# A change to a kernel

A Trainium2 kernel in raw Bass. Each change is traced through the code before it is run; then its result is given, and at the end why.

## The inputs

From the reference program:

~~~python
D_MODEL = 2048
BATCH = 1
SEQ = 512
DEPTH = 1
DEC_BATCH = 1
DEC_SEQ = 32
PAST_LEN = 512
CHUNK = 64
RMS_EPS = 1e-6
GDN_HEADS = 8
GDN_HEAD_DIM = 128
GDN_WIDTH = GDN_HEADS * GDN_HEAD_DIM
GDN_CONV = 4
GDN_CONV_DIM = 3 * GDN_WIDTH
DIFF_HEADS = 8
DIFF_HEAD_DIM = 64
DIFF_V_DIM = 2 * DIFF_HEAD_DIM
DIFF_QK_WIDTH = DIFF_HEADS * 2 * DIFF_HEAD_DIM
DIFF_WIDTH = DIFF_HEADS * DIFF_V_DIM
ATTN_BLOCK = 128
MEM_TOKENS = 256
MEM_HEADS = 4
MEM_HEAD_DIM = D_MODEL // MEM_HEADS
PEER_HEADS = 8
PEER_N_KEYS = 128
PEER_EXPERTS = PEER_N_KEYS * PEER_N_KEYS
PEER_TOPK = 16
PEER_QUERY_DIM = 256
PEER_HALF = PEER_QUERY_DIM // 2
PEER_BLOCK = 128
IN_SIZES = (GDN_CONV_DIM, GDN_WIDTH, GDN_HEADS, GDN_HEADS, DIFF_QK_WIDTH, DIFF_QK_WIDTH, DIFF_WIDTH, D_MODEL, D_MODEL)
IN_COLS = sum(IN_SIZES)
kernel_name = 'hybrid_stream_gdn_diffattn_peer_step'
~~~

The reference program's inputs, by name, type and shape:

~~~text
x_prompt: float32 [1, 512, 2048]
x_sample: float32 [1, 32, 2048]
cache_diff_k: float32 [1, 1, 512, 8, 128]
cache_diff_v: float32 [1, 1, 512, 8, 128]
state_gdn: float32 [1, 1, 8, 128, 128]
state_conv: float32 [1, 1, 3, 3072]
cache_mem_k: float32 [1, 1, 256, 4, 512]
cache_mem_v: float32 [1, 1, 256, 4, 512]
mem_prompt: float32 [1, 256, 2048]
norm_mix_g: float32 [1, 2048]
w_in: float32 [1, 2048, 11280]
gdn_conv_w: float32 [1, 4, 3072]
gdn_a_log: float32 [1, 8]
gdn_dt_bias: float32 [1, 8]
gdn_norm_g: float32 [1, 128]
diff_lambda_q1: float32 [1, 64]
diff_lambda_k1: float32 [1, 64]
diff_lambda_q2: float32 [1, 64]
diff_lambda_k2: float32 [1, 64]
diff_subln_g: float32 [1, 128]
w_branch_a: float32 [1, 1024, 2048]
w_branch_b: float32 [1, 1024, 2048]
w_out: float32 [1, 2048, 2048]
norm_cross_g: float32 [1, 2048]
norm_mem_g: float32 [1, 2048]
w_mq: float32 [1, 2048, 2048]
w_mk: float32 [1, 2048, 2048]
w_mv: float32 [1, 2048, 2048]
w_mo: float32 [1, 2048, 2048]
norm_ffn_g: float32 [1, 2048]
peer_w_q: float32 [1, 2048, 2048]
peer_sub_keys: float32 [1, 8, 2, 128, 128]
peer_u: float32 [1, 16384, 2048]
peer_v: float32 [1, 16384, 2048]
final_norm_g: float32 [2048]
~~~

## The kernel

This version passes the check below. Parts that the changes do not touch are left out, as marked.

~~~python
from contextlib import ExitStack
import numpy as np
import concourse.bass as bass
from concourse import mybir
F32 = mybir.dt.float32
U32 = mybir.dt.uint32
ACT = mybir.ActivationFunctionType
ALU = mybir.AluOpType
AX = mybir.AxisListType
P = 128
D = 2048
KD = D // P
NP_, NS = 512, 32
NT = NP_ + NS
HN = NT // 2
MEM = 256
HEADS = 8
DH = 128
CH = 64
NCH = NP_ // CH
NPAD = NP_ + CH
LEVELS = 6
MH, MD = 4, 512
EPS = 1e-6
NKEY = 128
TOPK = 16
QT = 5
R = 4
GT = 136
LAM_INIT = 0.2
T_MV, T_MK, T_GDN, T_DIFF, T_GATE = 0, 16, 32, 64, 96
T_MERGE, T_OUT, T_MQ, T_MO, T_PQ, T_U = 104, 136, 152, 168, 184, 200
N_STREAM = T_U
CONST = {}
# ... lines 35 to 39 left out
N_CONST = _n
SMALL = {}
_n = 0
for _name, _w in [("g_mix", KD), ("g_cross", KD), ("g_mem", KD), ("g_ffn", KD), ("g_final", KD),
                  ("g_gdn", 1), ("g_diff", 1), ("dt_bias", 1), ("a_log", 1), ("lambdas", 4 * 64),
                  ("conv_w", 3 * HEADS * 4), ("conv_state", 3 * HEADS * 3)]:
    SMALL[_name] = (_n, _w)
    _n += _w
N_SMALL = _n
def program(nc, t):
    with ExitStack() as ctx:
        def sem(name):
            return ctx.enter_context(nc.semaphore(name))
        ring = ctx.enter_context(nc.sbuf_tensor("ring", [P, R, D], F32))
        H = ctx.enter_context(nc.sbuf_tensor("H", [P, KD, NT], F32))
        BIG = 2 * KD * NT
        OAB_N = HEADS * NPAD + HEADS * NT
        arena = ctx.enter_context(nc.sbuf_tensor("arena", [P, BIG + OAB_N], F32))
        TMP_N = 7680
        tmp = ctx.enter_context(nc.sbuf_tensor("tmp", [P, TMP_N], F32))
        const = ctx.enter_context(nc.sbuf_tensor("const", [P, N_CONST], F32))
        small = ctx.enter_context(nc.sbuf_tensor("small", [P, N_SMALL], F32))
        lamb = ctx.enter_context(nc.sbuf_tensor("lamb", [P, 8], F32))
        psum = ctx.enter_context(nc.psum_tensor("psum", [P, 8, 512], F32))
        def view(buf, start, *shape):
            n = int(np.prod(shape))
            v = buf[:, start:start + n]
            if len(shape) == 2:
                v = v.rearrange("p (a b) -> p a b", a=shape[0])
            if len(shape) == 3:
                v = v.rearrange("p (a b c) -> p a b c", a=shape[0], b=shape[1])
            return v, start + n
        def cst(name, rows=P):
            o, w = CONST[name]
            return const[0:rows, o:o + w]
        def sml(name):
            o, w = SMALL[name]
            return small[:, o:o + w]
# ... lines 78 to 80 left out
        acc = [psum[:, 2 * b:2 * b + 2, 0:HN] for b in range(2)]
        aux = [psum[:, 4 + 2 * b:6 + 2 * b, 0:HN] for b in range(2)]
        X, _ = view(arena, 0, KD, NT)
        M, _ = view(arena, KD * NT, KD, NT)
        QKV, qkv_end = view(arena, 0, 3 * HEADS, NPAD)
        OA, _ = view(arena, BIG, HEADS, NPAD)
        OB, _ = view(arena, BIG + HEADS * NPAD, HEADS, NT)
        OC, _ = view(arena, BIG, KD, NT)
        memT, _ = view(arena, BIG, KD, MEM)
        hmT, _ = view(arena, KD * NT, KD, MEM)
        stage = [view(tmp, 2000 + 1024 * b, 2, 512)[0] for b in range(2)]
        w_full = [sem(f"w_full{s}") for s in range(R)]
        tile_done = sem("tile_done")
        acc_free = sem("acc_free")
# ... lines 95 to 102 left out
        root, _ = view(tmp, TMP_N - 2 * HN, 2, HN)
        NORMS = ["mem", "mix", "cross", "ffn", "final"]
        def norm_halves(name):
            return [(0, MEM)] if name == "mem" else [(0, HN), (HN, HN)]
        def norm_act(act, name, src, dst):
            m = NORMS.index(name)
            for c in range(4):
                nc.scalar.activation(dst[:, 4 * c:4 * c + 4, :], src[:, 4 * c:4 * c + 4, :],
                                     ACT.Square).then_inc(sq_ready, 1)
            act.wait_ge(ss_ready, m + 1)
            halves = norm_halves(name)
            nc.scalar.activation(root[:, 0:len(halves), 0:halves[0][1]],
                                 psum[:, 4:4 + len(halves), 0:halves[0][1]],
                                 ACT.Sqrt, bias=eps, scale=1.0 / D).then_inc(root_ready, 1)
        def norm_pe(pe, name, dst):
            m = NORMS.index(name)
            for c in range(4):
                pe.wait_ge(sq_ready, 4 * m + c + 1)
                for k in range(4 * c, 4 * c + 4):
                    for b, (o, w) in enumerate(norm_halves(name)):
                        mm = nc.tensor.matmul(psum[:, 4 + b, 0:w], ones, dst[:, k, o:o + w],
                                              start=(k == 0), stop=(k == KD - 1))
            mm.then_inc(ss_ready, 1)
        def norm_dve(dve, name, src, dst, gain):
            m = NORMS.index(name)
            dve.wait_ge(root_ready, m + 1)
            halves = norm_halves(name)
            w = halves[0][1]
            rt = root[:, 0:len(halves), 0:w]
            nc.vector.reciprocal(rt, rt)
            dve.drain()
            for k in range(KD):
                mul = nc.vector.scalar_tensor_tensor(
                    out=dst[:, k, :].rearrange("p (h n) -> p h n", n=w),
                    in0=src[:, k, :].rearrange("p (h n) -> p h n", n=w),
                    scalar=gain[:, k:k + 1], in1=rt, op0=ALU.mult, op1=ALU.mult)
            mul.then_inc(norm_ready, 1)
        def freed(tile):
            return tile - 2 - T_MK + 1
        def gemm_tile(pe, tile, src):
            if isinstance(tile, tuple):
                i, per, off = tile
                full, free, k0 = i * (16 * per // R) + 16 * (off // R + 1), i * per + freed(off), off
            else:
                full, free, k0 = 16 * (tile // R + 1), freed(tile), tile
            pe.wait_ge(w_full[k0 % R], full)
            pe.wait_ge(acc_free, free)
            for k in range(KD):
                for b in range(2):
                    mm = nc.tensor.matmul(acc[k0 % 2][:, b, :], ring[:, k0 % R, k * P:(k + 1) * P],
                                          src[:, k, b * HN:(b + 1) * HN], start=(k == 0), stop=(k == KD - 1))
            mm.then_inc(tile_done, 1)
        def done(off, i=None, per=None):
            return off + 1 if i is None else i * per + (off + 1)
# ... lines 157 to 164 left out
        BG = arena[0:64, a_end:a_end + NPAD]
# ... lines 166 to 201 left out
        b8 = [psum[:, i, :] for i in range(8)]
        def hc(ap, w=CH):
            return ap.rearrange("p (h c) -> p h c", c=w)
        def two(b, rows=P):
            return psum[0:rows, b:b + 2, :].rearrange("p b (h c) -> p (b h) c", c=DH)
# ... lines 207 to 237 left out
        def hregion(start, a, b):
            return view(H[:, :, :].rearrange("p a b -> p (a b)"), start, a, b)
# ... lines 240 to 268 left out
        assert e <= TMP_N, e
        tiu = ctx.enter_context(nc.sbuf_tensor("tiu", [P, 2 * HEADS, TOPK], U32))
        selu = ctx.enter_context(nc.sbuf_tensor("selu", [P, 3, HEADS, TOPK], U32))
        pk = {n: sem("peer_" + n) for n in
              "keys_in qs s sev top gexp sl slT slTe oh g gev stored gin".split()}
        oh2, e = view(tmp, 0, 4, P)
        oh1, e = view(tmp, e, 4, P)
        oh2b, e = view(tmp, e, 4, P)
        oh1b, e = view(tmp, e, 4, P)
        OH2, OH1 = [oh2, oh2b], [oh1, oh1b]
        assert e <= 2048
        Gs, _ = view(arena, KD * NT, P, GT)
        vring, _ = view(arena, BIG, R, D)
        assert R * D <= OAB_N
        coef = [view(arena, KD * NT + b * 4 * NT, 4, NT)[0] for b in range(2)]
        gat = [view(arena, KD * NT + (2 + b) * 4 * NT, 4, NT)[0] for b in range(2)]
        hid, _ = view(tmp, 0, 2, NT)
        v_full, g_full = sem("v_full"), [sem("g_full0"), sem("g_full1")]
        hid_ready, hid_free, coef_ready, v_done = sem("hid_ready"), sem("hid_free"), sem("coef_ready"), sem("v_done")
        y_full, y_free = sem("y_full"), sem("y_free")
        y_out = sem("y_out")
        NG = NKEY // 4
        block = ctx.enter_context(nc.Block())
        @block.sync
        def _(sp):
            sp.dma_start(const[:, :], t["consts"]).then_inc(consts_in, 16)
            sp.dma_start(small[:, :], t["small"]).then_inc(consts_in, 16)
            sp.dma_start(memT, t["memT"]).then_inc(mem_in, 16)
            for k in range(R):
                sp.dma_start(ring[:, k, :], t["weights"][k]).then_inc(w_full[k], 16)
            sp.dma_start(X, t["xT"]).then_inc(x_in, 16)
            sp.dma_start(wba, t["w_ba"]).then_inc(ba_in, 16)
            with sp.Fori(1, N_STREAM // R) as i:
                for k in range(R):
                    src = t["weights"][bass.ds(i * R + k, 1)].rearrange("o p n -> p (o n)")
                    sp.wait_ge(tile_done, i * R + (k - R + 1))
                    sp.dma_start(ring[:, k, :], src).then_inc(w_full[k], 16)
            def load_u(group, reg=None):
                for k in range(R):
                    src = t["uT"][group * R + k] if reg is None else \
                        t["uT"][bass.ds(reg * R + (group * R + k), 1)].rearrange("o p n -> p (o n)")
                    n = T_U + (group - 1) * R + k + 1
                    sp.wait_ge(tile_done, n if reg is None else reg * R + n)
                    sp.dma_start(ring[:, k, :], src).then_inc(w_full[k], 16)
            def load_v(group, reg=None):
                src = t["v"][group * R:(group + 1) * R] if reg is None else \
                    t["v"][bass.ds(reg * R + group * R, R)]
                if reg is not None:
                    sp.wait_ge(v_done, reg + (2 + group))
                sp.dma_start(vring, src.rearrange("r p n -> p r n")).then_inc(v_full, 16)
            load_u(0)
            sp.wait_ge(pk["stored"], 32 * (NT // GT))
            load_v(0)
            load_u(1)
            with sp.Fori(0, NG - 2) as g:
                load_u(2, g)
                load_v(1, g)
            sp.wait_ge(v_done, 2 + NG - 1)
            sp.dma_start(vring, t["v"][(NG - 1) * R:NG * R].rearrange("r p n -> p r n")).then_inc(v_full, 16)
            sp.wait_ge(norm_ready, len(NORMS))
            sp.dma_start(t["y"], H[:, :, :]).then_inc(y_out, 16)
            sp.wait_ge(y_out, 16)
        @block.gpsimd
        def _(pool):
            nc.gpsimd.memset(xp[:, :, 0:3], 0.0).then_inc(zeroed, 1)
            for g in range(4):
                pool.wait_ge(staged, g + 1)
                pool.dma_start(t["mem_v"][:, :, g * 512:(g + 1) * 512], stage[g % 2]).then_inc(stage_out[g % 2], 16)
            for k in range(KD):
                pool.wait_ge(staged, 4 + k + 1)
                pool.dma_start(t["mem_k"][k], stage[k % 2][:, 0, 0:MEM]).then_inc(stage_out[k % 2], 16)
# ... lines 340 to 360 left out
            def rows_out(h, k_dst, v_dst):
                pool.wait_ge(at["qkv"], h * 3 + 3)
                pool.dma_start(k_dst, kh).then_inc(at["rows_out"], 16)
                pool.dma_start(v_dst, vh).then_inc(at["rows_out"], 16)
# ... lines 365 to 373 left out
            rows_out(HEADS - 1, t["k_rows"][HEADS - 1], t["v_rows"][HEADS - 1])
            pool.wait_ge(at["done"], HEADS)
            pool.wait_ge(at["rows_out"], 32 * HEADS)
            pool.dma_start(X, t["xT"]).then_inc(x_again, 16)
            for b in range(2):
                pool.wait_ge(stage_out[b], 16 * 10)
            with pool.Fori(0, MH) as h:
# ... lines 381 to 383 left out
                        t["cmem_v"][:, :, bass.ds(h * MD, MD)]]
                pool.wait_ge(ca["qfree"], h + 1)
                for dst, src in zip((mkp, mks, mvp, mvs), srcs):
                    pool.dma_start(dst, src).then_inc(ca_kv, 16)
            pool.wait_ge(x_done, 2)
            pool.dma_start(skT, t["sub_keys"]).then_inc(pk["keys_in"], 16)
            with pool.Fori(0, NT // GT) as g:
                dsts = [t["gates"][:, 64 * j:64 * j + 64, bass.ds(g * GT, GT)] for j in range(2)]
                pool.wait_ge(pk["gev"], g * (GT // 4) + (GT // 4 + 2))
                for j in range(2):
                    pool.dma_start(dsts[j], Gs[:, 64 * j:64 * j + 64, :]).then_inc(pk["stored"], 16)
            pool.wait_ge(pk["stored"], 32 * (NT // GT))
            for g in range(2):
                pool.dma_start(gat[g], t["gates"][:, 4 * g:4 * g + 4, :]).then_inc(g_full[g], 16)
            with pool.Fori(0, NG // 2 - 1) as i:
                for b in range(2):
                    src = t["gates"][:, bass.ds(i * 8 + (8 + 4 * b), 4), :]
                    pool.wait_ge(coef_ready, i * 8 + 4 * (b + 1))
                    pool.dma_start(gat[b], src).then_inc(g_full[b], 16)
        @block.tensor
        def _(pe):
            pe.wait_ge(consts_in, 32)
            def wait_first(semaphore, value):
                pe.wait_ge(semaphore, value)
                pe.sem_inc(pe_turn, 1)
            norm_pe(pe, "mem", hmT)
            pe.wait_ge(norm_ready, 1)
            for g in range(4):
                if g >= 2:
                    pe.wait_ge(mv_free, g - 1)
                for kq in range(4):
                    tile = T_MV + 4 * g + kq
                    pe.wait_ge(w_full[tile % R], 16 * (tile // R + 1))
                    for k in range(4):
                        for m in range(2):
                            mm = nc.tensor.matmul(psum[:, 2 * (g % 2) + m, :],
                                                  hmT[:, 4 * kq + k, m * P:(m + 1) * P],
                                                  ring[:, tile % R, k * 512:(k + 1) * 512],
                                                  start=(kq == 0 and k == 0), stop=(kq == 3 and k == 3))
                    mm.then_inc(tile_done, 1)
            pe.wait_ge(mv_free, 4)
            for n in range(KD):
                tile = T_MK + n
                pe.wait_ge(w_full[tile % R], 16 * (tile // R + 1))
                if n >= 2:
                    pe.wait_ge(acc_free, n - 1)
                for k in range(KD):
                    mm = nc.tensor.matmul(psum[:, 2 * (n % 2), 0:MEM], ring[:, tile % R, k * P:(k + 1) * P],
                                          hmT[:, k, :], start=(k == 0), stop=(k == KD - 1))
                mm.then_inc(tile_done, 1)
            norm_pe(pe, "mix", H)
            pe.wait_ge(norm_ready, 2)
# ... lines 436 to 573 left out
            with pe.Fori(0, 8) as i:
                for d in range(2):
                    gemm_tile(pe, (i, 4, T_MERGE + 2 * d), H)
                    tile = T_MERGE + 2 * d + 1
                    pe.wait_ge(w_full[tile % R], i * 16 + 16 * (tile // R + 1))
                    pe.wait_ge(acc_free, i * 4 + freed(tile))
                    pe.wait_ge(merged, i * 2 + (d + 1))
                    for k in range(HEADS):
# ... lines 582 to 585 left out
                    for k in range(HEADS):
                        for b in range(2):
                            mm = nc.tensor.matmul(aux[d % 2][:, b, :],
                                                  ring[:, tile % R, (HEADS + k) * P:(HEADS + k + 1) * P],
                                                  OB[:, k, b * HN:(b + 1) * HN],
                                                  start=(k == 0), stop=(k == HEADS - 1))
                    mm.then_inc(tile_done, 1)
            pe.wait_ge(merged, 17)
            with pe.Fori(0, 4) as i:
# ... lines 595 to 656 left out
                pe.wait_ge(pk["sl"], q + 1)
                for j in range(3):
                    mm = nc.tensor.transpose(psum[:, 4, j * P:(j + 1) * P], slots[:, j, :], ident)
                mm.then_inc(pk["slT"], 1)
            with pe.Fori(0, NT // 8) as i:
                for b in range(2):
                    pe.wait_ge(pk["oh"], i * 2 + (b + 1))
                    for n in range(4):
                        mm = nc.tensor.matmul(psum[:, 6 + b, n * P:(n + 1) * P], OH2[b][:, n, :], OH1[b][:, n, :],
                                              start=True, stop=True)
                    mm.then_inc(pk["g"], 1)
            def expert_u(group, reg=None):
                for k in range(R):
                    tile = T_U + group * R + k
                    gemm_tile(pe, tile if reg is None else (reg, 2 * R, tile), H)
            def expert_v(group, reg=None):
                n = group + 1
                pe.wait_ge(v_full, 16 * n if reg is None else reg * 32 + 16 * n)
                pe.wait_ge(coef_ready, 4 * n if reg is None else reg * 8 + 4 * n)
                for d in range(KD):
                    y = group * KD + d
                    pe.wait_ge(y_free, y + 1 if reg is None else reg * (2 * KD) + (y + 1))
                    for k in range(R):
                        for b in range(2):
                            mm = nc.tensor.matmul(aux[d % 2][:, b, :], vring[:, k, d * P:(d + 1) * P],
                                                  coef[group % 2][:, k, b * HN:(b + 1) * HN],
                                                  start=(k == 0), stop=(k == R - 1))
                    mm.then_inc(y_full, 1)
                pe.drain().then_inc(v_done, 1)
            pe.sem_inc(v_done, 2)
            pe.wait_ge(pk["gev"], NT // 4 + 2)
            expert_u(0)
            with pe.Fori(0, NG // 2 - 1) as i:
                expert_u(1, i)
                expert_v(0, i)
                expert_u(2, i)
                expert_v(1, i)
            expert_u(NG - 1)
            expert_v(NG - 2)
            expert_v(NG - 1)
            norm_pe(pe, "final", H)
        @block.scalar
        def _(act):
            act.wait_ge(consts_in, 32)
            act.wait_ge(mem_in, 16)
            norm_act(act, "mem", memT, hmT)
            for g in range(4):
                act.wait_ge(tile_done, T_MV + 4 * g + 4)
                if g >= 2:
                    act.wait_ge(stage_out[g % 2], 16)
# ... lines 707 to 709 left out
            for n in range(KD):
                act.wait_ge(tile_done, T_MK + n + 1)
                act.wait_ge(stage_out[n % 2], 16 * (2 + n // 2))
                nc.scalar.activation(stage[n % 2][:, 0, 0:MEM], psum[:, 2 * (n % 2), 0:MEM], ACT.Copy)\
                    .then_inc(acc_free, 1)
                act.drain().then_inc(staged, 1)
            act.wait_ge(x_in, 16)
# ... lines 717 to 721 left out
            ba = psum[:, 6:8, 0:HN]
            def halves(ap):
                return ap.rearrange("p (h n) -> p h n", n=HN)
            bgw = BG[:, 0:NT]
            dt, al = sml("dt_bias")[32:40, :], sml("a_log")[32:40, :]
            nc.scalar.activation(halves(bgw[0:8, :]), ba[0:8], ACT.Sigmoid)
            nc.scalar.activation(halves(bgt[32:40, 0:NT]), ba[32:40], ACT.Abs, bias=dt)
            nc.scalar.activation(halves(bgw[32:40, :]), ba[32:40], ACT.Relu, bias=dt).then_inc(ba_free, 1)
            act.drain()
            nc.scalar.activation(bgt[32:40, 0:NT], bgt[32:40, 0:NT], ACT.Exp, scale=-1.0)
# ... lines 732 to 736 left out
            with act.Fori(0, HEADS) as i:
                for j in range(3):
                    tail = state[:, bass.ds(i * 3 + j, 1), :].rearrange("p o n -> p (o n)")
                    act.wait_ge(tile_done, done(T_GDN + j, i, 4))
                    a = acc[(T_GDN + j) % 2]
                    nc.scalar.activation(xp[:, j, 3 + NP_:6 + NP_], tail, ACT.Copy)
                    nc.scalar.activation(xp[:, j, 3:3 + HN], a[:, 0, :], ACT.Copy)
                    nc.scalar.activation(xp[:, j, 3 + HN:3 + NP_], a[:, 1, 0:NP_ - HN], ACT.Copy)
                    nc.scalar.activation(xp[:, j, 6 + NP_:6 + NT], a[:, 1, NP_ - HN:HN], ACT.Copy)\
                        .then_inc(acc_free, 1)
                    act.drain().then_inc(raw_ready, 1)
                    act.wait_ge(conv_done, i * 3 + (j + 1))
# ... lines 749 to 757 left out
                z = OA[:, bass.ds(i, 1), 0:NT].rearrange("p o (h n) -> p (o h) n", n=HN)
                act.wait_ge(tile_done, done(T_GDN + 3, i, 4))
                nc.scalar.activation(z, acc[1], ACT.Silu).then_inc(acc_free, 1)
                act.wait_ge(qk_ss, i + 1)
                for j in range(2):
                    sq = nc.scalar.activation(halves(rqk[:, j, 0:NT]), aux[j], ACT.Sqrt, bias=eps)
                sq.then_inc(qk_root, 1)
            def gdn_block(c, dyn):
                one = c + 1
                nc.scalar.activation(Qc, QKV[:, 0:HEADS, dyn], ACT.Copy)
                nc.scalar.activation(bc, BG[:, dyn], ACT.Copy).then_inc(s["c_qb"], 1)
                act.wait_ge(s["p_kt"], one)
                nc.scalar.activation(Kt[0:CH], two(4, CH), ACT.Copy).then_inc(s["a_kvt"], 1)
                act.wait_ge(s["p_vt"], one)
                nc.scalar.activation(Vt[0:CH], two(6, CH), ACT.Copy).then_inc(s["a_kvt"], 1)
                act.wait_ge(s["d_dd"], one)
                nc.scalar.activation(ET[0:CH], ET[0:CH], ACT.Exp)
# ... lines 775 to 777 left out
                for lv in range(1, LEVELS):
                    act.wait_ge(s["p_x"], c * LEVELS + (lv + 1))
                    nc.scalar.activation(XS[0:CH], hc(b8[0])[0:CH], ACT.Copy).then_inc(s["a_x"], 1)
                act.wait_ge(s["p_vn"], one)
                nc.scalar.activation(VN[0:CH], two(6, CH), ACT.Copy).then_inc(s["a_vn"], 1)
                act.wait_ge(s["p_o"], one)
                nc.scalar.activation(sqo, hc(b8[3]), ACT.Square).then_inc(s["a_o"], 1)
# ... lines 785 to 794 left out
            with act.Fori(0, HEADS) as h:
# ... lines 796 to 803 left out
                nc.scalar.activation(vt[:, 0:4, :], psum[:, 6, :].rearrange("p (b n) -> p b n", b=4), ACT.Copy)
                nc.scalar.activation(vt[0:NS, 4, :], psum[0:NS, 7, 0:P], ACT.Copy).then_inc(at["vt"], 1)
                for q in range(QT):
                    w = P * (q + 1) if q < 4 else NT
# ... lines 808 to 814 left out
                    if q < 4:
                        nc.scalar.activation(aT[:, 0:q + 1, :],
                                             psum[:, 6, 0:w].rearrange("p (b n) -> p b n", n=P),
                                             ACT.Copy).then_inc(at["aT"], 1)
                    else:
                        nc.scalar.activation(aT[0:NS, 1, 0:NS], psum[0:NS, 6, P:P + NS], ACT.Copy)
                        nc.scalar.activation(aT[:, 0, :], psum[:, 6, 0:P], ACT.Copy).then_inc(at["aT"], 1)
                    if q == 3:
                        act.wait_ge(at["o"], h * 5 + 4)
# ... lines 824 to 830 left out
                act.wait_ge(at["oss"], h + 1)
                nc.scalar.activation(ort, aux[0], ACT.Sqrt, bias=eps, scale=1.0 / DH).then_inc(at["rt"], 1)
                act.wait_ge(at["rows_out"], h * 32 + 32)
            with act.Fori(0, 2) as i:
                for k in range(4):
                    gate = M[:, bass.ds(i * 4 + (HEADS + k), 1), :].rearrange("p o (h n) -> p (o h) n", n=HN)
                    act.wait_ge(tile_done, done(T_GATE + k, i, 4))
                    nc.scalar.activation(gate, acc[k % 2], ACT.Sigmoid).then_inc(acc_free, 1)
            act.drain()
            with act.Fori(0, 8) as i:
                for d in range(2):
                    act.wait_ge(tile_done, done(T_MERGE + 2 * d, i, 4))
                    act.wait_ge(merged, i * 2 + (d + 1))
                    nc.scalar.activation(sgb, acc[0], ACT.Sigmoid).then_inc(acc_free, 1)
                    act.drain().then_inc(gates_ready, 1)
            act.wait_ge(x_done, 1)
            norm_act(act, "cross", X, H)
            act.wait_ge(norm_ready, 3)
            with act.Fori(0, 4) as i:
                for k in range(4):
                    dst = M[:, bass.ds(i * 4 + k, 1), :].rearrange("p o (h n) -> p (o h) n", n=HN)
                    act.wait_ge(tile_done, done(T_MQ + k, i, 4))
                    nc.scalar.activation(dst, acc[k % 2], ACT.Copy, scale=MD ** -0.5).then_inc(acc_free, 1)
            act.drain()
            act.sem_inc(ca["oev"], 2)
            with act.Fori(0, MH) as h:
                nc.scalar.activation(qst, M[:, bass.ds(h * 4, 4), :], ACT.Copy).then_inc(ca["T"], 1)
                act.wait_ge(ca["m"], h * 2 + 1)
                for q in range(4):
# ... lines 860 to 865 left out
                act.wait_ge(ca["pT"], h * 2 + 1)
                nc.scalar.activation(pmT, psum[:, 4:6, :], ACT.Copy).then_inc(ca["T"], 1)
                act.wait_ge(ca["pT"], h * 2 + 2)
                nc.scalar.activation(pmTs, psum[:, 6, 0:2 * NS].rearrange("p (b n) -> p b n", b=2),
                                     ACT.Copy).then_inc(ca["T"], 1)
                for k in range(4):
                    o = OC[:, bass.ds(h * 4 + k, 1), :].rearrange("p o n -> p (o n)")
# ... lines 873 to 879 left out
            with act.Fori(0, 4) as i:
                for k in range(4):
                    act.wait_ge(tile_done, done(T_PQ + k, i, 4))
                    nc.scalar.activation(halves(qps[:, k, :]), acc[k % 2], ACT.Copy).then_inc(acc_free, 1)
                    act.drain().then_inc(pk["qs"], 1)
            with act.Fori(0, QT) as q:
# ... lines 886 to 889 left out
                nc.scalar.activation(cols, psum[:, 4, 0:3 * P].rearrange("p (j n) -> p j n", j=3), ACT.Copy)\
                    .then_inc(pk["slTe"], 1)
            act.sem_inc(pk["gev"], 2)
            for g in range(NT // GT):
                if g:
                    act.wait_ge(pk["stored"], 32 * g)
                with act.Fori(0, GT // 8) as i:
                    for b in range(2):
                        dst = Gs[:, :, bass.ds(i * 8 + 4 * b, 4)].rearrange("p a n -> p n a")
                        act.wait_ge(pk["g"], i * 2 + (g * (GT // 4) + b + 1))
                        nc.scalar.activation(dst, psum[:, 6 + b, :].rearrange("p (n a) -> p n a", n=4),
                                             ACT.Copy).then_inc(pk["gev"], 1)
            with act.Fori(0, NG) as g:
                for k in range(R):
                    b = k % 2
                    act.wait_ge(tile_done, done(T_U + k, g, R))
                    act.wait_ge(hid_free, g * R + (k + 1))
                    nc.scalar.activation(halves(hid[:, b, :]), acc[b], ACT.Gelu_apprx_tanh).then_inc(acc_free, 1)
                    act.drain().then_inc(hid_ready, 1)
            act.wait_ge(x_done, 3)
            norm_act(act, "final", X, H)
        @block.vector
        def _(dve):
            dve.wait_ge(consts_in, 32)
            lm = sml("lambdas").rearrange("p (a n) -> p a n", a=4)
            for a in range(2):
                nc.vector.tensor_tensor(tmp[:, 6000 + 64 * a:6064 + 64 * a], lm[:, 2 * a, :], lm[:, 2 * a + 1, :],
                                        ALU.mult)
            dve.drain()
            nc.vector.tensor_reduce(lamb[:, 0:2], tmp[:, 6000:6128].rearrange("p (a n) -> p a n", a=2), AX.X,
                                    ALU.add).then_inc(lam_parts, 1)
# ... lines 921 to 960 left out
            def over_heads(mask):
                return mask.unsqueeze(1).to_broadcast([CH, HEADS, CH])
# ... lines 963 to 1083 left out
            def residual(first):
                with dve.Fori(0, 4) as i:
                    for k in range(4):
                        dst = X[:, bass.ds(i * 4 + k, 1), :].rearrange("p o (h n) -> p (o h) n", n=HN)
                        dve.wait_ge(tile_done, done(first + k, i, 4))
                        nc.vector.tensor_tensor(dst, dst, acc[k % 2], ALU.add).then_inc(acc_free, 1)
                dve.drain().then_inc(x_done, 1)
# ... lines 1091 to 1124 left out
            NEG = -3.0e38
# ... lines 1126 to 1193 left out
            with dve.Fori(0, NT // 8) as i:
                for b in range(2):
                    def col(j):
                        return slotT[:, j, bass.ds(i * 8 + 4 * b, 4)].unsqueeze(2).to_broadcast([P, 4, P])
                    row = iota.unsqueeze(1).to_broadcast([P, 4, P])
                    c1, c2, c3 = col(0), col(1), col(2)
                    dve.wait_ge(pk["gev"], i * 2 + (b + 1))
                    nc.vector.tensor_tensor(OH2[b], c2, row, ALU.is_equal)
                    nc.vector.tensor_tensor(OH1[b], c1, row, ALU.is_equal)
                    dve.drain()
                    nc.vector.tensor_tensor(OH1[b], OH1[b], c3, ALU.mult)
                    dve.drain().then_inc(pk["oh"], 1)
            dve.sem_inc(hid_free, 2)
            dve.sem_inc(y_free, 2)
            def expert_coef(group, reg=None):
                b = group % 2
                dve.wait_ge(v_done, group + 1 if reg is None else reg * 2 + (group + 1))
                n = 16 * (group // 2 + 1)
                dve.wait_ge(g_full[b], n if reg is None else reg * 16 + n)
                for k in range(R):
                    n = group * R + k + 1
                    dve.wait_ge(hid_ready, n if reg is None else reg * (2 * R) + n)
                    nc.vector.tensor_tensor(coef[b][:, k, :], hid[:, k % 2, :], gat[b][:, k, :], ALU.mult)\
                        .then_inc(hid_free, 1)
                    dve.drain().then_inc(coef_ready, 1)
            def expert_sum(group, reg=None):
                for d in range(KD):
                    n = group * KD + d + 1
                    dve.wait_ge(y_full, n if reg is None else reg * (2 * KD) + n)
                    dst = X[:, d, :].rearrange("p (h n) -> p h n", n=HN)
                    nc.vector.tensor_tensor(dst, dst, aux[d % 2], ALU.add).then_inc(y_free, 1)
            expert_coef(0)
            with dve.Fori(0, NG // 2 - 1) as i:
                expert_coef(1, i)
                expert_sum(0, i)
                expert_coef(2, i)
                expert_sum(1, i)
            expert_coef(NG - 1)
            expert_sum(NG - 2)
            dve.drain()
            expert_sum(NG - 1)
            dve.drain().then_inc(x_done, 1)
            norm_dve(dve, "final", X, H, sml("g_final"))
INPUTS = [("consts", (P, N_CONST)), ("small", (P, N_SMALL)), ("xT", (P, KD, NT)), ("memT", (P, KD, MEM)),
          ("w_ba", (P, KD, 64)), ("weights", (N_STREAM, P, D)), ("uT", (NKEY, P, D)), ("v", (NKEY, P, D)),
          ("sub_keys", (P, 2 * HEADS, NKEY)), ("state_in", (P, HEADS, DH)), ("ndist", (P, 4, NP_)),
          ("ndist_s", (NS, NT)), ("cache_k", (HEADS, P, NP_)), ("cache_v", (HEADS, P, 4, DH)),
          ("cmem_k", (KD, P, MEM)), ("cmem_v", (P, 2, D))]
OUTPUTS = [("y", (P, KD, NT)), ("k_rows", (HEADS, P, NT)), ("v_rows", (HEADS, P, NT)),
           ("mem_k", (KD, P, MEM)), ("mem_v", (P, 2, D)), ("state_p", (P, HEADS, DH)),
           ("state_s", (P, HEADS, DH)), ("conv_state", (P, HEADS, 18))]
def constants():
    c = np.zeros((P, N_CONST), np.float32)
    def put(name, a):
        o, w = CONST[name]
        a = np.asarray(a, np.float32)
        c[:a.shape[0], o:o + w] = a
# ... lines 1251 to 1259 left out
    put("iota", np.tile(np.arange(P), (P, 1)))
    put("eps", np.full((P, 2), EPS))
    put("slopes", np.tile(2.0 ** (-8.0 * (np.arange(HEADS) + 1) / HEADS), (P, 1)))
# ... lines 1263 to 1267 left out
def tiles(w):
    K, N = w.shape
    return w.reshape(K // P, P, N // P, P).transpose(2, 1, 0, 3).reshape(N // P, P, -1)
def chunked(w):
    return w.T.reshape(w.shape[1] // P, P, w.shape[0]).transpose(1, 0, 2)
def lay_out(i):
# ... lines 1274 to 1295 left out
    small = np.zeros((P, N_SMALL), np.float32)
    def put(name, v, rows=slice(0, P)):
        o, w = SMALL[name]
        small[rows, o:o + w] = v
    for name, src in (("g_mix", "norm_mix_g"), ("g_cross", "norm_cross_g"), ("g_mem", "norm_mem_g"),
                      ("g_ffn", "norm_ffn_g")):
# ... lines 1302 to 1322 left out
def kernel(**inputs):
# ... lines 1324 to 1329 left out
    for name, shape in INPUTS:
# ... lines 1331 to 1333 left out
        t[name] = nc.dram_tensor("in_" + name, a.shape, F32, kind="ExternalInput").ap()
    for name, shape in OUTPUTS:
        t[name] = nc.dram_tensor("out_" + name, shape, F32, kind="ExternalOutput").ap()
    t["gates"] = nc.dram_tensor("gates", (P, NKEY, NT), F32, kind="Internal").ap()
# ... lines 1338 to 1351 left out
~~~

## The check

Each version is built for the chip and then run in the instruction-level simulator with its race detector on. The run must end, and the outputs must be finite and agree with the reference within bounds. A version can fail by a data race, a semaphore race, a deadlock, NaN or inf, wrong values, a read of memory that it has not written, or a refusal by the build. The simulator fills memory that was never written with NaN and refuses most reads of bytes that still belong to an earlier tile. The race detector takes semaphore waits and drains, with what follows from them, as order. Queue order serves between TensorE's matmuls and transposes, except in the row-tile case below; on another engine it does not order a compute instruction's write after an earlier compute instruction's read, whatever the distance. It also counts as data races, when nothing orders them, two engines on one PSUM bank and 32-partition quadrant, reads included; two matmuls from different row tiles of one tiling mode into one bank and quadrant; and two Pool instructions in which different Q7 cores both read or both write the same 16 partitions, the cores being counted from each operand's start partition. A wait on an engine's compute instruction covers its earlier compute instructions. Most reads of SBUF or PSUM bytes last written under another tensor's name are refused, padding included.

## Change 1, to the kernel above

~~~diff
--- before.py
+++ after.py
@@ -3,6 +3,7 @@
 import concourse.bass as bass
 from concourse import mybir
 F32 = mybir.dt.float32
+F32R = mybir.dt.float32r
 U32 = mybir.dt.uint32
 ACT = mybir.ActivationFunctionType
 ALU = mybir.AluOpType
@@ -50,6 +51,7 @@
     with ExitStack() as ctx:
         def sem(name):
             return ctx.enter_context(nc.semaphore(name))
+        base = -(-nc.sbuf_base // 32) * 32
         ring = ctx.enter_context(nc.sbuf_tensor("ring", [P, R, D], F32))
         H = ctx.enter_context(nc.sbuf_tensor("H", [P, KD, NT], F32))
         BIG = 2 * KD * NT
@@ -278,16 +280,41 @@
         OH2, OH1 = [oh2, oh2b], [oh1, oh1b]
         assert e <= 2048
         Gs, _ = view(arena, KD * NT, P, GT)
-        vring, _ = view(arena, BIG, R, D)
-        assert R * D <= OAB_N
-        coef = [view(arena, KD * NT + b * 4 * NT, 4, NT)[0] for b in range(2)]
-        gat = [view(arena, KD * NT + (2 + b) * 4 * NT, 4, NT)[0] for b in range(2)]
-        hid, _ = view(tmp, 0, 2, NT)
-        v_full, g_full = sem("v_full"), [sem("g_full0"), sem("g_full1")]
-        hid_ready, hid_free, coef_ready, v_done = sem("hid_ready"), sem("hid_free"), sem("coef_ready"), sem("v_done")
+        ROW = 4
+        AT_RING, AT_H, AT_M, AT_TMP = 0, R * D * ROW, (R * D + KD * NT + KD * NT) * ROW, \
+            (R * D + KD * NT + BIG + OAB_N) * ROW
+        def placed(name, offset, shape, dt=F32R):
+            v = nc.alloc_sbuf_tensor_at(name, [P] + list(shape), dt, offset=base + offset)
+            return v[tuple(slice(None) for _ in range(1 + len(shape)))]
+        def as_f32(ap):
+            return ap.bitcast(F32)
+        h_hi = placed("h_hi", AT_M, [KD, NT])
+        h_lo = placed("h_lo", AT_M + KD * NT * ROW, [KD, NT])
+        GR = 2
+        NG = NKEY // GR
+        SLOT = D * ROW
+        u_raw = [placed(f"u_raw{b}", AT_RING + 2 * b * SLOT, [D], F32) for b in range(2)]
+        u_lo = [placed(f"u_lo{b}", AT_RING + 2 * b * SLOT, [D]) for b in range(2)]
+        u_hi = [placed(f"u_hi{b}", AT_RING + (2 * b + 1) * SLOT, [D]) for b in range(2)]
+        v_raw = placed("v_raw", AT_H, [GR, D], F32)
+        v_lo = placed("v_lo", AT_H, [GR, D])
+        v_hi = placed("v_hi", AT_H + GR * SLOT, [GR, D])
+        assert AT_H + 2 * GR * SLOT <= AT_M - KD * NT * ROW
+        CB = GR * NT * ROW
+        coef_hi = [placed(f"coef_hi{b}", AT_TMP + 2 * b * CB, [GR, NT]) for b in range(2)]
+        coef_lo = [placed(f"coef_lo{b}", AT_TMP + (2 * b + 1) * CB, [GR, NT]) for b in range(2)]
+        gat = [placed(f"gat{b}", AT_TMP + (4 + b) * CB, [GR, NT], F32) for b in range(2)]
+        hid = placed("hid", AT_TMP + 6 * CB, [2, NT], F32)
+        assert 6 * CB + 2 * NT * ROW <= TMP_N * ROW
+        u_in, v_in, g_full = [sem("u_in0"), sem("u_in1")], sem("v_in"), [sem("g_full0"), sem("g_full1")]
+        h_rounded, h_split = sem("h_rounded"), sem("h_split")
+        u_rounded, u_split, u_done = sem("u_rounded"), sem("u_split"), sem("u_done")
+        v_rounded, v_split, v_done = sem("v_rounded"), sem("v_split"), sem("v_done")
+        hid_ready, hid_free, coef_ready = sem("hid_ready"), sem("hid_free"), sem("coef_ready")
         y_full, y_free = sem("y_full"), sem("y_free")
         y_out = sem("y_out")
-        NG = NKEY // 4
+        def upto(count, reg=None, per=0):
+            return count if reg is None else reg * per + count
         block = ctx.enter_context(nc.Block())
         @block.sync
         def _(sp):
@@ -304,27 +331,29 @@
                     sp.wait_ge(tile_done, i * R + (k - R + 1))
                     sp.dma_start(ring[:, k, :], src).then_inc(w_full[k], 16)
             def load_u(group, reg=None):
-                for k in range(R):
-                    src = t["uT"][group * R + k] if reg is None else \
-                        t["uT"][bass.ds(reg * R + (group * R + k), 1)].rearrange("o p n -> p (o n)")
-                    n = T_U + (group - 1) * R + k + 1
-                    sp.wait_ge(tile_done, n if reg is None else reg * R + n)
-                    sp.dma_start(ring[:, k, :], src).then_inc(w_full[k], 16)
+                for k in range(GR):
+                    n = group * GR + k
+                    src = t["uT"][n] if reg is None else \
+                        t["uT"][bass.ds(reg * (2 * GR) + n, 1)].rearrange("o p n -> p (o n)")
+                    if n >= 2:
+                        sp.wait_ge(u_done, upto(n - 1, reg, 2 * GR))
+                    sp.dma_start(u_raw[k], src).then_inc(u_in[k], 16)
             def load_v(group, reg=None):
-                src = t["v"][group * R:(group + 1) * R] if reg is None else \
-                    t["v"][bass.ds(reg * R + group * R, R)]
-                if reg is not None:
-                    sp.wait_ge(v_done, reg + (2 + group))
-                sp.dma_start(vring, src.rearrange("r p n -> p r n")).then_inc(v_full, 16)
+                src = t["v"][group * GR:(group + 1) * GR] if reg is None else \
+                    t["v"][bass.ds(reg * (2 * GR) + group * GR, GR)]
+                if group >= 1:
+                    sp.wait_ge(v_done, upto(group + 2, reg, 2))
+                sp.dma_start(v_raw, src.rearrange("r p n -> p r n")).then_inc(v_in, 16)
+            sp.wait_ge(tile_done, N_STREAM)
             load_u(0)
-            sp.wait_ge(pk["stored"], 32 * (NT // GT))
+            sp.wait_ge(h_split, 1)
+            load_u(1)
             load_v(0)
-            load_u(1)
-            with sp.Fori(0, NG - 2) as g:
-                load_u(2, g)
-                load_v(1, g)
-            sp.wait_ge(v_done, 2 + NG - 1)
-            sp.dma_start(vring, t["v"][(NG - 1) * R:NG * R].rearrange("r p n -> p r n")).then_inc(v_full, 16)
+            with sp.Fori(0, NG // 2 - 1) as i:
+                for g in range(2):
+                    load_u(g + 2, i)
+                    load_v(g + 1, i)
+            load_v(NG - 1)
             sp.wait_ge(norm_ready, len(NORMS))
             sp.dma_start(t["y"], H[:, :, :]).then_inc(y_out, 16)
             sp.wait_ge(y_out, 16)
@@ -393,12 +422,13 @@
                 for j in range(2):
                     pool.dma_start(dsts[j], Gs[:, 64 * j:64 * j + 64, :]).then_inc(pk["stored"], 16)
             pool.wait_ge(pk["stored"], 32 * (NT // GT))
+            pool.wait_ge(pk["gev"], NT // 4 + 2)
             for g in range(2):
-                pool.dma_start(gat[g], t["gates"][:, 4 * g:4 * g + 4, :]).then_inc(g_full[g], 16)
+                pool.dma_start(gat[g], t["gates"][:, GR * g:GR * g + GR, :]).then_inc(g_full[g], 16)
             with pool.Fori(0, NG // 2 - 1) as i:
                 for b in range(2):
-                    src = t["gates"][:, bass.ds(i * 8 + (8 + 4 * b), 4), :]
-                    pool.wait_ge(coef_ready, i * 8 + 4 * (b + 1))
+                    src = t["gates"][:, bass.ds(i * (2 * GR) + GR * (2 + b), GR), :]
+                    pool.wait_ge(coef_ready, i * (2 * GR) + GR * (b + 1))
                     pool.dma_start(gat[b], src).then_inc(g_full[b], 16)
         @block.tensor
         def _(pe):
@@ -666,25 +696,34 @@
                                               start=True, stop=True)
                     mm.then_inc(pk["g"], 1)
             def expert_u(group, reg=None):
-                for k in range(R):
-                    tile = T_U + group * R + k
-                    gemm_tile(pe, tile if reg is None else (reg, 2 * R, tile), H)
+                for k in range(GR):
+                    n = group * GR + k
+                    pe.wait_ge(u_split, upto(n + 1, reg, 2 * GR))
+                    pe.wait_ge(acc_free, upto(freed(T_U + n), reg, 2 * GR))
+                    for c in range(KD):
+                        w_hi, w_lo = u_hi[k][:, c * P:(c + 1) * P], u_lo[k][:, c * P:(c + 1) * P]
+                        for j, (w, h) in enumerate(((w_hi, h_hi), (w_hi, h_lo), (w_lo, h_hi))):
+                            for b in range(2):
+                                mm = nc.tensor.matmul(acc[k][:, b, :], w, h[:, c, b * HN:(b + 1) * HN],
+                                                      start=(c == 0 and j == 0), stop=(c == KD - 1 and j == 2))
+                    mm.then_inc(u_done, 1)
             def expert_v(group, reg=None):
-                n = group + 1
-                pe.wait_ge(v_full, 16 * n if reg is None else reg * 32 + 16 * n)
-                pe.wait_ge(coef_ready, 4 * n if reg is None else reg * 8 + 4 * n)
+                pe.wait_ge(v_split, upto(group + 1, reg, 2))
+                pe.wait_ge(coef_ready, upto(GR * (group + 1), reg, 2 * GR))
+                c_hi, c_lo = coef_hi[group % 2], coef_lo[group % 2]
                 for d in range(KD):
-                    y = group * KD + d
-                    pe.wait_ge(y_free, y + 1 if reg is None else reg * (2 * KD) + (y + 1))
-                    for k in range(R):
-                        for b in range(2):
-                            mm = nc.tensor.matmul(aux[d % 2][:, b, :], vring[:, k, d * P:(d + 1) * P],
-                                                  coef[group % 2][:, k, b * HN:(b + 1) * HN],
-                                                  start=(k == 0), stop=(k == R - 1))
+                    pe.wait_ge(y_free, upto(group * KD + d + 1, reg, 2 * KD))
+                    for k in range(GR):
+                        w_hi, w_lo = v_hi[:, k, d * P:(d + 1) * P], v_lo[:, k, d * P:(d + 1) * P]
+                        for j, (w, c) in enumerate(((w_hi, c_hi), (w_hi, c_lo), (w_lo, c_hi))):
+                            for b in range(2):
+                                mm = nc.tensor.matmul(aux[d % 2][:, b, :], w, c[:, k, b * HN:(b + 1) * HN],
+                                                      start=(k == 0 and j == 0), stop=(k == GR - 1 and j == 2))
                     mm.then_inc(y_full, 1)
                 pe.drain().then_inc(v_done, 1)
             pe.sem_inc(v_done, 2)
             pe.wait_ge(pk["gev"], NT // 4 + 2)
+            pe.wait_ge(h_split, 1)
             expert_u(0)
             with pe.Fori(0, NG // 2 - 1) as i:
                 expert_u(1, i)
@@ -899,13 +938,37 @@
                         act.wait_ge(pk["g"], i * 2 + (g * (GT // 4) + b + 1))
                         nc.scalar.activation(dst, psum[:, 6 + b, :].rearrange("p (n a) -> p n a", n=4),
                                              ACT.Copy).then_inc(pk["gev"], 1)
-            with act.Fori(0, NG) as g:
-                for k in range(R):
-                    b = k % 2
-                    act.wait_ge(tile_done, done(T_U + k, g, R))
-                    act.wait_ge(hid_free, g * R + (k + 1))
-                    nc.scalar.activation(halves(hid[:, b, :]), acc[b], ACT.Gelu_apprx_tanh).then_inc(acc_free, 1)
-                    act.drain().then_inc(hid_ready, 1)
+            act.wait_ge(pk["stored"], 32 * (NT // GT))
+            nc.scalar.activation(h_hi, H[:, :, :], ACT.Copy).then_inc(h_rounded, 1)
+            def round_u(n, k, reg=None):
+                act.wait_ge(u_in[k], upto(16 * (n // 2 + 1), reg, 16 * GR))
+                nc.scalar.activation(u_hi[k], u_raw[k], ACT.Copy).then_inc(u_rounded, 1)
+            def gelu(n, k, reg=None):
+                act.wait_ge(u_done, upto(n + 1, reg, 2 * GR))
+                act.wait_ge(hid_free, upto(n + 1, reg, 2 * GR))
+                nc.scalar.activation(halves(hid[:, k, :]), acc[k], ACT.Gelu_apprx_tanh).then_inc(acc_free, 1)
+                act.drain().then_inc(hid_ready, 1)
+            def round_v(group, reg=None):
+                act.wait_ge(v_in, upto(16 * (group + 1), reg, 32))
+                nc.scalar.activation(v_hi, v_raw, ACT.Copy).then_inc(v_rounded, 1)
+            act.wait_ge(pk["gev"], NT // 4 + 2)
+            round_u(0, 0)
+            round_u(1, 1)
+            gelu(0, 0)
+            round_u(2, 0)
+            gelu(1, 1)
+            round_u(3, 1)
+            with act.Fori(0, NG // 2 - 1) as i:
+                for g in range(2):
+                    round_v(g, i)
+                    gelu(GR * (g + 1), 0, i)
+                    round_u(GR * (g + 2), 0, i)
+                    gelu(GR * (g + 1) + 1, 1, i)
+                    round_u(GR * (g + 2) + 1, 1, i)
+            round_v(NG - 2)
+            gelu(GR * (NG - 1), 0)
+            gelu(GR * (NG - 1) + 1, 1)
+            round_v(NG - 1)
             act.wait_ge(x_done, 3)
             norm_act(act, "final", X, H)
         @block.vector
@@ -1205,33 +1268,56 @@
                     dve.drain().then_inc(pk["oh"], 1)
             dve.sem_inc(hid_free, 2)
             dve.sem_inc(y_free, 2)
-            def expert_coef(group, reg=None):
+            dve.wait_ge(h_rounded, 1)
+            nc.vector.tensor_tensor(h_lo, H[:, :, :], as_f32(h_hi), ALU.subtract)
+            dve.drain().then_inc(h_split, 1)
+            def split_u(n, k, reg=None):
+                dve.wait_ge(u_rounded, upto(n + 1, reg, 2 * GR))
+                nc.vector.tensor_tensor(u_lo[k], u_raw[k], as_f32(u_hi[k]), ALU.subtract).then_inc(u_split, 1)
+            def split_v(group, reg=None):
+                dve.wait_ge(v_rounded, upto(group + 1, reg, 2))
+                nc.vector.tensor_tensor(v_lo, v_raw, as_f32(v_hi), ALU.subtract).then_inc(v_split, 1)
+            def coefficients(group, k, reg=None):
                 b = group % 2
-                dve.wait_ge(v_done, group + 1 if reg is None else reg * 2 + (group + 1))
-                n = 16 * (group // 2 + 1)
-                dve.wait_ge(g_full[b], n if reg is None else reg * 16 + n)
-                for k in range(R):
-                    n = group * R + k + 1
-                    dve.wait_ge(hid_ready, n if reg is None else reg * (2 * R) + n)
-                    nc.vector.tensor_tensor(coef[b][:, k, :], hid[:, k % 2, :], gat[b][:, k, :], ALU.mult)\
-                        .then_inc(hid_free, 1)
-                    dve.drain().then_inc(coef_ready, 1)
-            def expert_sum(group, reg=None):
-                for d in range(KD):
-                    n = group * KD + d + 1
-                    dve.wait_ge(y_full, n if reg is None else reg * (2 * KD) + n)
+                n = group * GR + k
+                if k == 0:
+                    dve.wait_ge(v_done, upto(group + 1, reg, 2))
+                    dve.wait_ge(g_full[b], upto(16 * (group // 2 + 1), reg, 16))
+                dve.wait_ge(hid_ready, upto(n + 1, reg, 2 * GR))
+                c = hid[:, k, :]
+                nc.vector.tensor_tensor(c, c, gat[b][:, k, :], ALU.mult)
+                dve.drain()
+                nc.vector.tensor_copy(coef_hi[b][:, k, :], c)
+                dve.drain()
+                nc.vector.tensor_tensor(coef_lo[b][:, k, :], c, as_f32(coef_hi[b][:, k, :]), ALU.subtract)\
+                    .then_inc(hid_free, 1)
+                dve.drain().then_inc(coef_ready, 1)
+            def expert_sum(group, chunks, reg=None):
+                for d in chunks:
+                    dve.wait_ge(y_full, upto(group * KD + d + 1, reg, 2 * KD))
                     dst = X[:, d, :].rearrange("p (h n) -> p h n", n=HN)
                     nc.vector.tensor_tensor(dst, dst, aux[d % 2], ALU.add).then_inc(y_free, 1)
-            expert_coef(0)
+            split_u(0, 0)
+            split_u(1, 1)
+            coefficients(0, 0)
+            split_u(2, 0)
+            coefficients(0, 1)
+            split_u(3, 1)
             with dve.Fori(0, NG // 2 - 1) as i:
-                expert_coef(1, i)
-                expert_sum(0, i)
-                expert_coef(2, i)
-                expert_sum(1, i)
-            expert_coef(NG - 1)
-            expert_sum(NG - 2)
-            dve.drain()
-            expert_sum(NG - 1)
+                for g in range(2):
+                    split_v(g, i)
+                    coefficients(g + 1, 0, i)
+                    split_u(GR * (g + 2), 0, i)
+                    coefficients(g + 1, 1, i)
+                    expert_sum(g, range(4), i)
+                    split_u(GR * (g + 2) + 1, 1, i)
+                    expert_sum(g, range(4, KD), i)
+            split_v(NG - 2)
+            coefficients(NG - 1, 0)
+            coefficients(NG - 1, 1)
+            expert_sum(NG - 2, range(KD))
+            split_v(NG - 1)
+            expert_sum(NG - 1, range(KD))
             dve.drain().then_inc(x_done, 1)
             norm_dve(dve, "final", X, H, sml("g_final"))
 INPUTS = [("consts", (P, N_CONST)), ("small", (P, N_SMALL)), ("xT", (P, KD, NT)), ("memT", (P, KD, MEM)),
~~~

### Trace

1. The diff in order.
 - F32R and `base` (the rounded `nc.sbuf_base`) are added.
 - The ring-based expert buffers give way to `placed` tensors: u in the ring bytes, v in H, h_hi/h_lo over M and OA/OB, coef/gat/hid in tmp. GR=2, NG=64, with new semaphores.
 - SP: `load_u` and `load_v` have new waits. Pool: gat DMAs move 2 rows and wait on `gev`.
 - PE: three F32R products per tile into acc (banks 0-3) and aux (banks 4-7).
 - ACT rounds H, u and v and runs gelu. DVE forms the low parts, the coefficients and the sums; two drain sites change, one of them between the last two sums.

2. Placement in bytes. ring is 4*2048*4 = 32768, H 16*544*4 = 34816, arena (17408+8960)*4 = 105472, tmp 30720. AT_M skips ring, H and X, so it is M. h_hi takes 34816 there; h_lo starts at the OA region, which has 35840. The two together cover exactly Gs (17408 floats). v_raw plus v_hi is 32768, within H's 34816. In tmp, 6*4352 + 4352 = 30464, within 30720. Every size is a multiple of 32, so consecutive allocation from `base` matches. No net SBUF space is added. `alloc_sbuf_tensor_at` itself is not printed.

3. Are h_hi and h_lo written while Gs is still being stored? ACT runs `act.wait_ge(pk["stored"], 32 * (NT // GT))`, which is 128, all eight stores, before writing h_hi. DVE writes h_lo after `h_rounded`. PE waits `h_split`, which rides on a DVE drain. H was last written under its own name by the ffn norm, so both reads of it are valid.

4. Can the first u or v DMA overwrite live bytes? SP waits `tile_done` 200. Expert matmuls no longer raise it, and 200 is the full stream count, so every ring and H gemm has ended. v_raw goes into H only after `h_split`, which covers the ACT read (through h_rounded) and the DVE read. Closed.

5. The u slots. For n=2 SP waits u_done 1, for n=3 it waits 2; in trip i, load_u(2) has n=4,5 and waits 3+4i and 4+4i. Last trip i=30, g=1: n = 126 and 127. u_in[k] gains 32 per trip, as `16 * GR` says. ACT writes u_hi after u_in, hence after the PE read and the DVE read of tile n-2. DVE writes u_lo over u_raw in one elementwise instruction, after ACT's read (`u_rounded`). The next DMA follows PE's last matmul. The chain is closed in both directions.

6. acc and the count of acc_free. freed(200) = 183; 184 tiles from T_MK to 199 give 184, so n=0 and n=1 start. n=2 waits 185, met by gelu(0). In the loop the step is 4 per trip, two tiles for each of two groups. Banks of acc[k] are therefore handed over before each overwrite.

7. The v buffers. v_done begins at 2. load_v(1) waits 3, that is expert_v(0); load_v(63) waits 65, that is expert_v(62). The loop loads 1 to 62. round_v(62) waits 16*63. v_hi is written after v_in, which follows PE's drain; split_v reads v_hi before v_split frees PE. No access is left open.

8. gat and tmp. Could gat land on bytes of tmp still in use? Pool now waits gev 138 = 136+2, the last evacuation, which follows the last OH matmul and so DVE's drain after reading slotT. Later loads wait coef_ready 4i+2 and 4i+4, the ends of groups 2i and 2i+1. g_full[1] ends at 16+31*16 = 512, and coef(63) waits 512.

9. coefficients. Group g waits v_done g+1, so expert_v(g-2) has released that coef buffer. The product into hid, the copy into coef_hi and the subtraction are separated by drains. hid_free rides on the subtraction, the last reader of hid; gelu(n) waits n+1 against an initial 2. The first write over OH bytes follows hid_ready, from gelu(0), after PE's u_done, behind the OH matmuls in PE order.

10. Does the circular schedule stall? PE u(0) gives u_done 1,2; SP loads u2, u3, v0. ACT: gelu0, round2, gelu1, round3, round_v0. DVE: coef(0,0), split2, coef(0,1), split3, split_v0. PE u(1) gives u_done 3,4; SP loads u4, u5, then waits v_done 3. ACT: gelu2, round4, gelu3, round5. DVE: coef(1,0), split4, coef(1,1), sums 0-3, split5, remaining sums. PE v(0) needs v_split 1 and coef_ready 2, both set. v_done 3 frees load_v(1), and u(2) has u_split 6 and acc_free 188. A middle trip repeats this shifted by 4 and 2.
 At the end, u(63) needs u_split 128 (split127 in trip 30). gelu(127) needs hid_free 128, met by coefficient 125. coef(63) needs v_done 64, from v(61). load_v(63) follows v(62), and sum(62) runs before split_v(63). No cycle.

11. The removed drain between sum(62) and sum(63): is X[:, d] read before its earlier write lands? For sum(63,0), PE's v(63) first waits y_free 63*16+1 = 1009; minus the initial 2, that is 1007 finished sums, through sum(62,14). Its y_full then releases DVE, so the write by sum(62,0) is ordered. Each later d waits one further sum. In the loop the drains in `coefficients` also stand between groups. Closed.

12. Operands. The F32R inputs to matmul are written as F32R: h_hi, u_hi and v_hi by ACT, the lows and coef_hi by DVE. `as_f32` bitcasts the same handle. Outputs are fp32 PSUM slices of 272 columns, within one bank; start is set on the first product and stop on the last for each bank. The omitted term is lo*lo, so values should stay near fp32. The Trainium skill does not say how many bits float32r keeps.

13. The final norm. x_done 3 follows sum(63,15) and a drain, hence PE's last read of v and DVE's last of hid. ACT then rewrites all of H under H, and root under tmp lies over hid bytes no longer read. The y DMA reads H after the norm. Counts such as y_free's 2*KD per trip match two groups of 16.

14. Weighing. The riskiest new access is the X read in the last sum, where a drain was removed; `pe.wait_ge(y_free, upto(group * KD + d + 1, reg, 2 * KD))` orders it. Next comes h_hi over Gs, closed by the `stored` wait of 128. What remains is the builder's acceptance of placed F32R tensors, with no printed line against it. The forecast is a pass.

Verdict before the run: it passes the check (chance of passing: 81 in 100).

### Result

The version passed the check.

## Why change 1 passed

A near version was refused by the build:

~~~text
AssertionError: SBUF tensor h_hi_49 offset=118881 not aligned to 32
  line 1424, in kernel: program(nc, t)
  line 291, in program: h_hi = placed("h_hi", AT_M, [KD, NT])
  line 287, in placed: v = nc.alloc_sbuf_tensor_at(name, [P] + list(shape), dt, offset=base + offset)
~~~

From that version to this one:

~~~diff
--- before.py
+++ after.py
@@ -52,5 +52,5 @@
         def sem(name):
             return ctx.enter_context(nc.semaphore(name))
-        base = nc.sbuf_base
+        base = -(-nc.sbuf_base // 32) * 32
         ring = ctx.enter_context(nc.sbuf_tensor("ring", [P, R, D], F32))
         H = ctx.enter_context(nc.sbuf_tensor("H", [P, KD, NT], F32))
~~~

The change overlays new names on memory that is already allocated: `placed` passes `offset=base + offset` to `alloc_sbuf_tensor_at`. The place where this most easily broke is the start address, and the line that keeps it right is `base = -(-nc.sbuf_base // 32) * 32`.

The near version had `base = nc.sbuf_base` and was refused at `h_hi = placed("h_hi", AT_M, [KD, NT])` with offset 118881 "not aligned to 32". AT_M is (8192 + 8704 + 8704) * 4 = 102400, so the raw base was 16481, one byte past 515 * 32. Rounded up it is 16512, and h_hi starts at 118912 = 3716 * 32. The rule comes from the message. The Trainium skill's SBUF page asks only for element alignment, which 118881 also misses for a 4-byte type.

Every other offset handed to `placed` is also a multiple of 32: SLOT is 8192, CB is 4352 and AT_TMP is 173056. One aligned base therefore serves all of them. Rounding up also fits `ring` starting at the next multiple of 32, which is likely, since the allocator is not printed.

For ordering, the removed drain before the last sum is covered by PE's `y_free` wait of 1009, which needs 1007 finished sums.

On a chip. No chip run of this version is shown, and a pass in the simulator leaves that open.

The trace in hindsight. Step 2 decided the layout: its byte totals recount correctly. It took the rounded base as given and did not test why the rounding is needed, so the edge that the near version hit was only touched.

Step 1 is false in "two drain sites change": on DVE one plain drain is removed and three are added, one for `h_split` and two in `coefficients`. The counts in steps 3 to 11 recount correctly, including 1009 less 2 in step 11.

The result settles step 14's doubt about the builder accepting placed F32R tensors, and step 12's about precision within the check's bounds. Step 3's ffn norm write of H, and what earlier readers of H do, rested on left-out lines.

To carry over. When a kernel overlays tensors at computed SBUF offsets, add the real allocation base to each offset and check the sum against the builder's 32-byte alignment, not only the offsets' sizes.
